# A change to a kernel

A Trainium2 kernel in Tile. Each change is traced through the code before it is run; then its result is given, and at the end why.

## The inputs

From the reference program:

~~~python
D_MODEL = 1024
BATCH = 1
SEQ = 1024
DEPTH = 2
HEAD_DIM = 64
BLOCK = 128
DIFF_HEADS = 6
DIFF_QK_DIM = HEAD_DIM // 2
DIFF_V_DIM = HEAD_DIM
DIFF_WIDTH = DIFF_HEADS * DIFF_V_DIM
GMLP_GROUPS = 4
GMLP_GROUP_DIM = 64
GMLP_WIDTH = GMLP_GROUPS * GMLP_GROUP_DIM
CHUNK = 128
SWA_HEADS = 6
SWA_KV_HEADS = 2
SWA_GROUP = SWA_HEADS // SWA_KV_HEADS
SWA_WIDTH = SWA_HEADS * HEAD_DIM
WINDOW = 128
MIX_WIDTH = DIFF_WIDTH + GMLP_WIDTH + SWA_WIDTH
IN_SIZES = (DIFF_HEADS * 2 * DIFF_QK_DIM, DIFF_HEADS * 2 * DIFF_QK_DIM, DIFF_WIDTH,
            GMLP_WIDTH, GMLP_WIDTH,
            SWA_WIDTH, SWA_KV_HEADS * HEAD_DIM, SWA_KV_HEADS * HEAD_DIM)
IN_WIDTH = 384 + 384 + 384 + 256 + 256 + 384 + 128 + 128
D_FF = ((-(-8 * D_MODEL // 3) + 255) // 256) * 256
PLE_DIM = 256
N_ATTN_HEADS = DIFF_HEADS + SWA_HEADS
ALIBI_MAX_EXP = 8.0
EPS = 1e-6
NEG_INF = -1e30
kernel_name = 'hybrid_parallel_group_encoder_block'
_drawn_inputs = setup_inputs
def setup_inputs(seed: int = 0) -> dict:
    key = jax.random.key(seed)
    ks = jax.random.split(key, 24)
    def nrm(k, shape, scale):
        return jax.random.normal(k, shape, jnp.float32) * scale
    def gain(k, shape):
        return 1.0 + 0.05 * jax.random.normal(k, shape, jnp.float32)
    L = DEPTH
    return {
        'x': nrm(ks[0], (BATCH, SEQ, D_MODEL), 1.0),
        'p': nrm(ks[1], (DEPTH, BATCH, SEQ, PLE_DIM), 1.0),
        'g_pre_mix': gain(ks[2], (L, D_MODEL)),
        'w_in': nrm(ks[3], (L, D_MODEL, IN_WIDTH), D_MODEL ** -0.5),
        'lam_q1': nrm(ks[4], (L, DIFF_QK_DIM), 0.1),
        'lam_k1': nrm(ks[5], (L, DIFF_QK_DIM), 0.1),
        'lam_q2': nrm(ks[6], (L, DIFF_QK_DIM), 0.1),
        'lam_k2': nrm(ks[7], (L, DIFF_QK_DIM), 0.1),
        'g_diff_sub': gain(ks[8], (L, DIFF_V_DIM)),
        'gmlp_ln_g': gain(ks[9], (L, GMLP_WIDTH)),
        'gmlp_ln_b': nrm(ks[10], (L, GMLP_WIDTH), 0.02),
        'w_spatial': nrm(ks[11], (L, GMLP_GROUPS, CHUNK, CHUNK), CHUNK ** -0.5),
        'b_spatial': gain(ks[12], (L, GMLP_GROUPS, CHUNK)),
        'swa_sinks': nrm(ks[13], (L, SWA_HEADS), 0.5),
        'w_out': nrm(ks[14], (L, MIX_WIDTH, D_MODEL), MIX_WIDTH ** -0.5),
        'g_post_mix': gain(ks[15], (L, D_MODEL)),
        'g_pre_ffn': gain(ks[16], (L, D_MODEL)),
        'w_ffn_in': nrm(ks[17], (L, D_MODEL, 2 * D_FF), D_MODEL ** -0.5),
        'w_ffn_out': nrm(ks[18], (L, D_FF, D_MODEL), D_FF ** -0.5),
        'g_post_ffn': gain(ks[19], (L, D_MODEL)),
        'w_ple_up': nrm(ks[20], (L, PLE_DIM, D_MODEL), PLE_DIM ** -0.5),
        'w_ple_gate': nrm(ks[21], (L, D_MODEL, D_MODEL), D_MODEL ** -0.5),
        'g_ple_gate': gain(ks[22], (L, D_MODEL)),
        'g_ple_post': gain(ks[23], (L, D_MODEL)),
    }
def setup_inputs(seed=0):
    import zlib
    import numpy as np
    out = dict(_drawn_inputs(seed))
    spreads = {}
    factors = {'lam_q2': 7.857, 'gmlp_ln_b': 5.204, 'swa_sinks': 5.932, 'g_ple_gate': 4.39}
    for name, (base, spread) in spreads.items():
        noise = np.random.default_rng([zlib.crc32(name.encode()), seed]).standard_normal(out[name].shape)
        drawn = base * np.exp(spread * noise) if base else spread * noise
        out[name] = __import__('jax').numpy.asarray(drawn.astype(out[name].dtype))
    for name, factor in factors.items():
        out[name] = (out[name] * factor).astype(out[name].dtype)
    return out
~~~

## The kernel

This version passes the check below. Parts that the changes do not touch are left out, as marked.

~~~python
import math
from contextlib import ExitStack
import numpy as np
import concourse.bass as bass
import concourse.tile as tile
from concourse import mybir
from concourse.masks import make_identity
from concourse._compat import with_exitstack
F32 = mybir.dt.float32
F32R = mybir.dt.float32r
F16 = mybir.dt.float16
BF16 = mybir.dt.bfloat16
I32 = mybir.dt.int32
AF = mybir.ActivationFunctionType
ALU = mybir.AluOpType
AX = mybir.AxisListType
P = 128
DM = 1024
S = 1024
NT = S // P
KT = DM // P
DEPTH = 2
HD = 64
DH = 6
SH = 6
GROUPS = 4
DFF = 2816
ND = DFF // P
PLE = 256
EPS = 1e-6
BIG = 1e32
HUGE = 3.0e38
C_AQ, C_AK, C_AV, C_BU, C_BV, C_CQ, C_CK, C_CV = 0, 384, 768, 1152, 1408, 1664, 2048, 2176
SLOPES = [float(np.exp2(np.float32(-8.0) * np.float32(k) / np.float32(12.0))) for k in range(1, 13)]
SWA_SLOPES, DIFF_SLOPES = SLOPES[:SH], SLOPES[SH:]
SCORE_BANKS = (0, 2)
PROJ_BANKS = (5, 6, 7)
AV_BANKS = (6, 7)
PT_BANKS = (4, 5)
FILL = "q03RrQ21"
FILL_FIRST = 5
STACK_AT = {11: (2,), 20: (3, 4, 5)}
WIDE_P = set(range(2, 28, 3)) | set(range(28, 38))
MIX_LAG = 3
GAINS_AT = 44
WO_AT = 37
BUFS = {"W": 6, "F": 2, "raw": 2, "A": 7, "P": 4, "PT": 3, "G": 2, "O": 3, "lay": 1}
# ... lines 48 to 55 left out
):
    nc = tc.nc
    sb = ctx.enter_context(tc.tile_pool(name="sb", bufs=1))
    psp = ctx.enter_context(tc.tile_pool(name="ps", bufs=1, space=bass.MemoryType.PSUM))
    drp = ctx.enter_context(tc.tile_pool(name="dr", bufs=1, space=bass.MemoryType.DRAM))
    uid = [0]
    def nm(s):
        uid[0] += 1
        return f"{s}_{uid[0]}"
    def new(tag, shape, dt=F32):
        return sb.tile(shape, dt, tag=tag, name=nm(tag), bufs=BUFS[tag])
    def stat(k):
        if spos[0] + k > 256:
            spos[0] = 0
        spos[0] += k
        return stats[:, spos[0] - k : spos[0]]
    banks = psp.tile([P, 8, 512], F32, name="banks")
    stamp, held = list(range(8)), set()
    def pick(starts, width, hold):
        ok = [i for i in starts if not held & set(range(i, i + width))]
        i = min(ok, key=lambda j: max(stamp[j : j + width]))
        for j in range(i, i + width):
            stamp[j] = max(stamp) + 1
            if hold:
                held.add(j)
        return i
    def pbank2(hold=False):
        i = pick(SCORE_BANKS, 2, hold)
        return banks[:, i : i + 2]
    def pbank(among=range(4, 8), hold=False):
        i = pick(among, 1, hold)
        b = banks[:, i]
        bank_of[id(b)] = (i, b)
        return b
    bank_of = {}
    def pfree(b):
        i = bank_of[id(b)][0]
        held.discard(i)
        stamp[i] = max(stamp) + 1
    def region(dt=F32):
        return new("A", [P, 4, 1024], dt)
    def rows_regions():
        a = [region(), region()]
        def row(t):
            return a[t // 4][:, t % 4]
        row.a = a
        return row
    def x_regions():
        x = [[region(F32R) for _ in range(2)] for _ in range(2)]
        return x, lambda t: (x[t // 4][0][:, t % 4], x[t // 4][1][:, t % 4])
    stats = sb.tile([P, 256], F32, name="stats")
    spos = [0]
    ident = sb.tile([P, P], F32, name="ident")
    make_identity(nc, ident)
    neghalf = sb.tile([P, 8], F32, name="neghalf")
    nc.vector.memset(neghalf, -0.5)
    dist = sb.tile([P, 1920], F16, name="dist")
    wtab = sb.tile([P, 384], BF16, name="wtab")
    qscale = sb.tile([P, 8], F32, name="qscale")
# ... lines 115 to 119 left out
    x1_d = [[drp.tile([P, DM], F32, name=f"x1_{l}_{t}") for t in range(NT)] for l in range(DEPTH)]
    x3_d = [[drp.tile([P, DM], F32, name=f"x3_{l}_{t}") for t in range(NT)] for l in range(DEPTH - 1)]
    e_d = [[drp.tile([P, DM], F32, name=f"e_{l}_{t}") for t in range(NT)] for l in range(DEPTH)]
    f_d = [[drp.tile([P, 2, 512], F32, name=f"f_{l}_{d}") for d in range(ND)] for l in range(DEPTH)]
    pre_d = [[drp.tile([P, 2, S], F32, name=f"pre_{l}_{b}") for b in range(6)] for l in range(DEPTH)]
    def x_src(l, t):
        return x[0, t * P : (t + 1) * P, :] if l == 0 else x3_d[l - 1][t]
    def split(hi, lo, src, eng):
        nc.scalar.activation(hi, src, AF.Copy)
        eng.tensor_tensor(lo, src, hi.bitcast(F32), op=ALU.subtract)
    def pair(tag):
        if tag in "WF":
            w = new(tag, [P, 2, 1024], F32R)
            return w[:, 0], w[:, 1]
        return new(tag, [P, 1024], F32R), new(tag, [P, 1024], F32R)
    def unit(tag, pieces, eng=nc.vector, r=None, w=None):
        r = new("raw", [P, 1024]) if r is None else r
        for view, src in pieces(r):
            nc.sync.dma_start(view, src)
        w = pair(tag) if w is None else w
        split(w[0], w[1], r, eng)
        return w
    def cols_unit(tag, w, c0, eng=nc.vector):
        return unit(tag, lambda r: [(r.rearrange("p (k c) -> p k c", c=P),
                                     w[:, c0 : c0 + P].rearrange("(k p) c -> p k c", p=P))], eng)
    def rows_unit(tag, w, k, eng=nc.vector, r=None, to=None):
        return unit(tag, lambda r: [(r, w[k * P : (k + 1) * P, :])], eng, r, to)
    def rstd(ss, k, n):
        v = stat(k)
        nc.vector.tensor_scalar(v, ss, 1.0 / n, EPS, op0=ALU.mult, op1=ALU.add)
        r = stat(k)
        nc.gpsimd.tensor_tensor(r, v, neghalf[:, :k], op=ALU.pow)
        return r
    def norm(dst, src, junk, g):
        ss = stat(1)
        nc.scalar.activation(junk, src, AF.Square, accum_out=ss)
        r = rstd(ss, 1, DM)
        nc.vector.scalar_tensor_tensor(dst, src, r, g, op0=ALU.mult, op1=ALU.mult)
    def transposes(src, hf):
        pt = pbank()
        for j in range(4):
            c = (hf * 4 + j) * P
            nc.tensor.transpose(pt[:, j * P : (j + 1) * P], src[:, c : c + P], ident)
        return pt
    def to_X(src, dst):
        for hf in range(2):
            pt = transposes(src, hf)
            hi = dst[0][:, hf * 512 : (hf + 1) * 512]
            nc.scalar.activation(hi, pt, AF.Copy)
            nc.vector.tensor_tensor(dst[1][:, hf * 512 : (hf + 1) * 512], pt, hi.bitcast(F32), op=ALU.subtract)
    def gain(tag, g, l, t=None):
        t = new(tag, [P, DM]) if t is None else t
        nc.sync.dma_start(t, g[l : l + 1, :].to_broadcast([P, DM]))
        return t
    def rows_step(ps, x, units, k, halves=(0, 1)):
        for a, b in ((0, 0), (0, 1), (1, 0)):
            for hf in halves:
                nc.tensor.matmul(ps[:, hf], x[a][:, k * P : (k + 1) * P], units[k][b][:, hf * 512 : (hf + 1) * 512],
                                 start=(k == 0 and a == 0 and b == 0), stop=(k == len(units) - 1 and a == 1))
    def rows_mm(units, x):
        done = {}
        def get(t):
            if t not in done:
                done[t] = pbank2()
                for k in range(len(units)):
                    rows_step(done[t], x(t), units, k)
            return done[t]
        return get
    def cols_mm(po, w, half):
        for k in range(KT):
            for a, b in ((0, 0), (0, 1), (1, 0)):
                nc.tensor.matmul(po, w[a][:, k * P : (k + 1) * P],
                                 X[half][b][:, :, k * P : (k + 1) * P],
                                 start=(k == 0 and a == 0 and b == 0), stop=(k == KT - 1 and a == 1))
    def ple_prep(l, tags):
        pT = [pair("P") for _ in range(2)]
        for hf in range(2):
# ... lines 197 to 210 left out
    def ple_up(l, t, wup, pT, tag):
        ev = new(tag, [P, 2, 512])
        for hf in range(2):
            pe = pbank()
            for k in range(2):
                for a, b in ((0, 0), (0, 1), (1, 0)):
                    nc.tensor.matmul(pe, pT[k][a][:, t * P : (t + 1) * P], wup[k][b][:, hf * 512 : (hf + 1) * 512],
                                     start=(k == 0 and a == 0 and b == 0), stop=(k == 1 and a == 1))
            nc.scalar.activation(ev[:, hf], pe, AF.Copy)
        nc.sync.dma_start(e_d[l][t], ev)
    def load_wb(l, k):
        win = w_in[l]
        rows = slice(k * P, (k + 1) * P)
        return unit("W" if k < 6 else "F", lambda r: [
            (r[:, 0:384], win[rows, C_AV : C_AV + 384]),
            (r[:, 384:512], win[rows, C_CV : C_CV + 128]),
            (r[:, 512:1024], win[rows, C_BU : C_BU + 512])])
    T = rows_regions()
# ... lines 229 to 249 left out
    for l in range(DEPTH):
        lam_init = 0.8 - 0.6 * math.exp(-0.3 * l)
        win = w_in[l]
        lay = sb.tile([P, 288], F32, tag="lay", name=nm("lay"), bufs=BUFS["lay"])
# ... lines 254 to 275 left out
        nc.sync.dma_start(lng, gmlp_ln_g[l : l + 1, :].to_broadcast([P, 256]))
        nc.sync.dma_start(lnb, gmlp_ln_b[l : l + 1, :].to_broadcast([P, 256]))
        pw = pbank()
        for g in range(GROUPS):
            nc.tensor.transpose(pw[:, g * P : (g + 1) * P], wsr[:, g * P : (g + 1) * P], ident)
        nc.scalar.activation(wsT, pw, AF.Copy)
        wb = wb if l == 0 else []
        while len(wb) < KT:
            wb.append(load_wb(l, len(wb)))
        bmm = rows_mm(wb, xt)
        V = region()
        def vt(t, c0, n):
            c0 += (t % 2) * 512
            return V[:, t // 2, c0 : c0 + n]
        for t in range(NT):
            ps = bmm(t)
            nc.scalar.activation(vt(t, 0, 512), ps[:, 0], AF.Copy)
            nc.scalar.activation(T(t)[:, 384:640], ps[:, 1, 0:256], AF.Copy)
            bs, mv = stat(6), stat(2)
            nc.vector.bn_stats(bs, ps[:, 1, 256:512])
            nc.vector.bn_aggr(mv, bs)
            r = rstd_var(nc, stat, neghalf, mv[:, 1:2])
            vn = T(t)[:, 640:896]
            nc.vector.tensor_scalar(vn, ps[:, 1, 256:512], mv[:, 0:1], r, op0=ALU.subtract, op1=ALU.mult)
            nc.vector.tensor_tensor(vn, vn, lng, op=ALU.mult)
            nc.vector.tensor_tensor(vn, vn, lnb, op=ALU.add)
        def proj_qk(j, qk, tag):
            w = cols_unit(tag, win, (C_AQ, C_AK)[qk] + j * P)
            for hf in range(2):
                ps = pbank(PROJ_BANKS)
                cols_mm(ps, w, hf)
                st = new("G", [P, 2, 512], F32R)
                hi, lo = st[:, 0], st[:, 1]
                if qk == 0:
                    sc = qscale[:, j : j + 1]
                    nc.scalar.activation(hi, ps, AF.Copy, scale=sc)
                    nc.vector.scalar_tensor_tensor(lo, ps, sc, hi.bitcast(F32), op0=ALU.mult, op1=ALU.subtract)
                else:
                    nc.scalar.activation(hi, ps, AF.Copy)
                    nc.vector.tensor_tensor(lo, ps, hi.bitcast(F32), op=ALU.subtract)
                nc.sync.dma_start(pre_d[l][2 * j + qk][:, :, hf * 512 : (hf + 1) * 512], st.bitcast(F32))
                yield
        def c_view(t, b):
            return T(t)[:, 640 + P * b : 768 + P * b]
        ck = []
        def proj_c(b):
            if b < 3:
                def pieces(r):
                    rv = r.rearrange("p (k c) -> p k c", c=P)
                    return [(rv[:, :, 64 * g : 64 * g + 64],
                             win[:, C_CQ + 64 * (b + 3 * g) : C_CQ + 64 * (b + 3 * g) + 64]
                             .rearrange("(k p) c -> p k c", p=P)) for g in range(2)]
                w = unit("F", pieces, nc.vector)
            else:
                w = cols_unit("F", win, C_CK)
            for hf in range(2):
                ps = pbank(PROJ_BANKS)
                cols_mm(ps, w, hf)
                if b < 3:
                    nc.scalar.activation(T.a[hf][:, :, 640 + P * b : 768 + P * b],
                                         ps.rearrange("p (t c) -> p t c", c=P),
                                         AF.Copy, scale=qscale[:, 4 + b : 5 + b])
                else:
                    if hf == 0:
                        ck.append(new("W", [P, 2, S])[:, 0])
                    nc.scalar.activation(ck[0][:, hf * 512 : (hf + 1) * 512], ps, AF.Copy)
                yield
        def swa(t, b):
            k0, k1 = max(0, t - 1), min(NT, t + 2)
# ... lines 345 to 356 left out
            for g in range(2):
# ... lines 358 to 360 left out
                nc.vector.tensor_tensor_reduce(pg, sc[:, :n], wtab[:, off : off + n], SWA_SLOPES[h],
                                               nsink[:, h : h + 1], ALU.add, ALU.min, nmx[:, g : g + 1])
                nc.scalar.activation(pg, pg, AF.Exp, bias=nmx[:, g : g + 1], scale=-1.0, accum_out=ssum[:, g : g + 1])
            es = stat(2)
            nc.vector.tensor_tensor(es, nmx, sinks[:, b : b + 4 : 3], op=ALU.add)
            nc.scalar.activation(es, es, AF.Exp)
            yield
            po = pbank(AV_BANKS, hold=True)
            for g in range(2):
                pt = pbank(PT_BANKS)
                for j in range(nk):
                    nc.tensor.transpose(pt[:, j * P : (j + 1) * P], pr[:, g, j * P : (j + 1) * P], ident)
                pT_ = new("PT", [P, 512])
                nc.scalar.activation(pT_[:, :n], pt[:, :n], AF.Copy)
                for j in range(nk):
                    nc.tensor.matmul(po[64 * g : 64 * g + 64, 0:P],
                                     vt(k0 + j, 384 + 64 * g, 64), pT_[:, j * P : (j + 1) * P],
                                     start=(j == 0), stop=(j == nk - 1))
            nc.vector.tensor_tensor(ssum, ssum, es, op=ALU.add)
            rd = stat(2)
            nc.vector.reciprocal(rd, ssum)
            oT = new("O", [P, P])
            nc.scalar.activation(oT, po[:, 0:P], AF.Copy)
            pb = po[:, 256:384]
            nc.tensor.transpose(pb, oT, ident)
            nc.vector.tensor_tensor(c_view(t, b).rearrange("p (g d) -> p g d", g=2), pb.rearrange("p (g d) -> p g d", g=2),
                                    rd.unsqueeze(2).to_broadcast([P, 2, 64]), op=ALU.mult)
            pfree(po)
            yield
        late = []
        def stack(h, c):
            if h >= 4:
                if c == 0:
                    late.append(region(F32R))
                dst = late[-1][:, 2 * c : 2 * c + 2]
            else:
                dst = new("W", [P, 2, S], F32R)
            b0 = (h % 2) * 64 + c * 32
            for qk in range(2):
                base = pre_d[l][2 * (h // 2) + qk][b0 : b0 + 32]
                for i2 in range(2):
                    src = bass.AP(base.tensor, base.offset + (0 if qk == 0 else S * i2),
                                  [[S if qk == 0 else 0, 2], [2 * S, 32], [1, S]])
                    nc.sync.dma_start(dst[64 * i2 : 64 * i2 + 64, qk].bitcast(F32), src)
            return dst
        def diff(h, t, slots, i):
            nmx, s = stat(2), stat(2)
            if i not in WIDE_P:
                pr = [new("P", [P, 1024]) for _ in range(2)]
            else:
                pw = new("W", [P, 2, 1024])
                pr = [pw[:, 0], pw[:, 1]]
            for c in range(2):
# ... lines 414 to 418 left out
                nc.vector.tensor_tensor_reduce(pc, sc.rearrange("p a b -> p (a b)"),
                                               dist[:, 896 - 128 * t : 1920 - 128 * t], DIFF_SLOPES[h], HUGE,
                                               ALU.add, ALU.min, nmx[:, c : c + 1])
                nc.scalar.activation(pc, pc, AF.Exp, bias=nmx[:, c : c + 1], scale=-1.0, accum_out=s[:, c : c + 1])
            yield
            r = stat(2)
            nc.vector.reciprocal(r, s)
            cc = stat(1)
            nc.vector.tensor_scalar(cc, r[:, 1:2], s[:, 0:1], nlam, op0=ALU.mult, op1=ALU.mult)
            if i % 2:
                nc.gpsimd.tensor_scalar(pr[1], pr[1], cc, 1.0, op0=ALU.mult, op1=ALU.mult)
                nc.gpsimd.tensor_tensor(pr[0], pr[0], pr[1], op=ALU.add)
            else:
                nc.vector.scalar_tensor_tensor(pr[0], pr[1], cc, pr[0], op0=ALU.mult, op1=ALU.add)
            po = pbank(AV_BANKS, hold=True)
            for hf in range(2):
                pt = pbank(PT_BANKS)
                for j in range(4):
                    c0 = (hf * 4 + j) * P
                    nc.tensor.transpose(pt[:, j * P : (j + 1) * P], pr[0][:, c0 : c0 + P], ident)
                pT_ = new("PT", [P, 512])
                nc.scalar.activation(pT_, pt, AF.Copy)
                for j in range(4):
                    kt = hf * 4 + j
# ... lines 443 to 445 left out
            oT = new("O", [P, P])
            (nc.scalar.copy if i > 40 else nc.vector.tensor_copy)(oT, po[:, 0:P])
            pb = po[:, 256:384]
            nc.tensor.transpose(pb, oT, ident)
            y = T(t)[:, 64 * h : 64 * h + 64]
            if i < 32:
                nc.scalar.activation(y, pb[:, 0:64], AF.Copy, scale=r[:, 0:1])
            else:
                nc.vector.tensor_scalar(y, pb[:, 0:64], r[:, 0:1], None, op0=ALU.mult)
            nc.vector.scalar_tensor_tensor(y, pb[:, 64:128], r[:, 0:1], y, op0=ALU.mult, op1=ALU.add)
            pfree(po)
            yield
        def diff_norm(t):
            ya = T(t)[:, 0:384].rearrange("p (h d) -> p h d", d=64)
            sq = new("PT", [P, 512])
            sv = sq[:, :384].rearrange("p (h d) -> p h d", d=64)
            nc.scalar.activation(sv, ya, AF.Square)
            ss = stat(6)
            nc.vector.tensor_reduce(ss, sv, axis=AX.X, op=ALU.add)
            r = rstd(ss, 6, 64)
            nc.vector.tensor_tensor(sv, ya, r.unsqueeze(2).to_broadcast([P, 6, 64]), op=ALU.mult)
            nc.vector.tensor_tensor(ya, sv, gsub.unsqueeze(1).to_broadcast([P, 6, 64]), op=ALU.mult)
        wo, yT = [], []
        omm = rows_mm(wo, lambda t: (yT[0][:, t % 2 * 2], yT[0][:, t % 2 * 2 + 1]))
        HT1, HT2, B = [], [], {}
        def low(out, v, hi):
            nc.vector.tensor_tensor(out, v, hi.bitcast(F32), op=ALU.subtract)
        def bview(i):
            if i not in B:
                B[i] = region(F32R).rearrange("p (a h) c -> p a (h c)", a=2)
            return [B[i][:, a].rearrange("p (k s c) -> p s k c", k=4, c=P) for a in range(2)]
        def quarter(r, h):
            return r[:, h * 512 : (h + 1) * 512].rearrange("p (k c) -> p k c", c=P)
        def operand(i, s, x, y=None, op=None, eng=nc.vector):
            hi, lo = [v[:, s] for v in bview(i)]
            v = x
            if y is not None:
                v = new("PT", [P, 512]).rearrange("p (k c) -> p k c", c=P)
                eng.tensor_tensor(v, x, y, op=op)
            nc.scalar.activation(hi, v, AF.Copy)
            low(lo, v, hi)
        def first_operands(s):
            b11, b21 = quarter(HT1[0][:, s], 0), quarter(HT1[0][:, s], 1)
            operand(2, s, b11)
            operand(4, s, b21, b11, ALU.subtract, nc.gpsimd)
        def slice_operands(s):
            b11, b22 = quarter(HT1[0][:, s], 0), quarter(HT2[s], 1)
            operand(5, s, b22)
            operand(1, s, b11, b22, ALU.add, nc.vector if s == 3 else nc.gpsimd)
        def sums(s):
            operand(3, s, quarter(HT2[s], 0), quarter(HT2[s], 1), ALU.subtract)
            (nc.vector if s == 3 else nc.gpsimd).tensor_tensor(HT2[s], HT1[0][:, s], HT2[s], op=ALU.add)
        def last_operands():
            for i in (6, 7):
                for s in range(4):
                    operand(i, s, quarter(HT2[s], i - 6))
        def load_wo(n):
            for _ in range(min(n, KT - len(wo))):
                k = len(wo)
                if k < 5:
                    wo.append(rows_unit("F" if k < 2 else "W", w_out[l], k, nc.gpsimd))
                else:
                    wo.append(unit("W", lambda r: [(r[64 * g : 64 * g + 64],
                                                       w_out[l, 640 + 64 * (k - 5) + 192 * g :
                                                             704 + 64 * (k - 5) + 192 * g, :]) for g in range(2)], nc.gpsimd))
        def mix_out(t):
            load_wo(KT)
            diff_norm(t)
            yield
            if t == 0:
                yT.append(region(F32R))
            to_X(T(t), (yT[0][:, t % 2 * 2], yT[0][:, t % 2 * 2 + 1]))
            yield
            ps = omm(t)
            norm(T(t), ps.rearrange("p a b -> p (a b)"), T(t), gpm)
            xr = new("P" if t < 4 else "raw", [P, DM])
            nc.sync.dma_start(xr, x_src(l, t))
            nc.gpsimd.tensor_tensor(T(t), T(t), xr, op=ALU.add)
            nc.sync.dma_start(x1_d[l][t], T(t))
            norm(T(t), T(t), xr, gpf)
            yield
            if t == 0:
                HT1.append(region())
            if t >= 4:
                HT2.append(new("P", [P, DM]))
            if t == 7:
                for s in range(3):
                    sums(s)
            h = HT1[0][:, t] if t < 4 else HT2[t - 4]
            for hf in range(2):
                nc.scalar.activation(h[:, hf * 512 : (hf + 1) * 512], transposes(T(t), hf), AF.Copy)
            if t >= 4:
                first_operands(t - 4)
                slice_operands(t - 4)
            if t == 7:
                sums(3)
                last_operands()
            yield
        mix_step = skew(mix_out, NT, (2, 1, 0, -1))
        def chain(gens):
            for g in gens:
                yield from g
        def gmlp():
            for g in range(GROUPS):
                for hf in range(2):
                    pv = pbank()[:, 0:256].rearrange("p (t c) -> p t c", c=64)
                    nc.tensor.matmul(pv, wsT[:, g * P : (g + 1) * P], T.a[hf][:, :, 640 + 64 * g : 704 + 64 * g],
                                     start=True, stop=True)
                    ub = T.a[hf][:, :, 384 + 64 * g : 448 + 64 * g]
                    nc.vector.scalar_tensor_tensor(ub, pv, bsp[:, g : g + 1], ub, op0=ALU.add, op1=ALU.mult)
            yield
        for _ in chain((proj_qk(0, 0, "W"), proj_qk(0, 1, "W"), gmlp())):
            pass
        slots = {h: [stack(h, 0), stack(h, 1)] for h in range(2)}
        fill = chain([(proj_c(int(c)) if c in "0123" else proj_qk(1 + "qrQR".index(c) // 2, "qrQR".index(c) % 2, "F"))
                      for c in FILL])
        for _ in range(FILL_FIRST):
            next(fill)
        seq = [(h, t) for h in (0, 1, 2, 3) for t in range(NT)]
        seq += [(h, t) for t in range(NT) for h in (4, 5)]
        pend, spend = [], []
        ns, nf = 0, FILL_FIRST
        for i in range(len(seq) + 2):
            if i < len(seq):
# ... lines 570 to 572 left out
                if i == GAINS_AT:
                    gpm = gain("G", g_post_mix, l)
                    gpf = gain("G", g_pre_ffn, l)
                g = diff(h, t, slots[h], i)
                next(g)
                pend.append((g, h, t))
                if i >= WO_AT:
                    load_wo(1)
                while nf < min(16, FILL_FIRST + 0.558 * (i + 1)):
                    next(fill)
                    nf += 1
                while ns < min(24, 0.629 * (i - 5)):
                    sg = swa(ns % 8, [int(f) for f in FILL if f in "012"][ns // 8])
                    next(sg)
                    spend.append(sg)
                    ns += 1
            while len(spend) > (1 if ns < 24 else 0):
                next(spend.pop(0))
            while pend and (len(pend) > 1 or i >= len(seq) + (len(pend) < 2)):
                g, h, t = pend.pop(0)
                next(g)
                if h == 5 and t >= MIX_LAG:
                    next(mix_step, None)
                if i >= len(seq):
                    break
        for _ in mix_step:
            pass
        wfi, wfo = w_ffn_in[l], w_ffn_out[l]
        def ffn_weights(d):
            R = new("F", [P, 2, 2, 512])
            for j in range(2):
                nc.sync.dma_start(R[:, j].rearrange("p h (k c) -> p (h k) c", c=P),
                                  wfi[:, j * DFF + d * P : j * DFF + (d + 1) * P].rearrange("(k p) c -> p k c", p=P))
            Sa, Sd, S1 = new("G", [P, 2, 512]), new("G", [P, 2, 512]), new("PT", [P, 512])
            H4, L4, M4 = [new("W", [P, 4, 512], F32R) for _ in range(3)]
            M2 = new("raw", [P, 2, 512], F32R)
            nc.gpsimd.tensor_tensor(Sa, R[:, :, 0], R[:, :, 1], op=ALU.add)
            nc.scalar.activation(H4[:, 0:2], Sa, AF.Copy)
            nc.scalar.activation(M4[:, 3], R[:, 1, 1], AF.Copy)
            nc.scalar.activation(M4[:, 2], R[:, 0, 0], AF.Copy)
            nc.gpsimd.tensor_tensor(S1, R[:, 0, 0], R[:, 1, 1], op=ALU.add)
            nc.gpsimd.tensor_tensor(Sd, R[:, 0], R[:, 1], op=ALU.subtract)
            nc.scalar.activation(M4[:, 1], S1, AF.Copy)
            nc.scalar.activation(H4[:, 2:4], Sd, AF.Copy)
            low(L4[:, 0:2], Sa, H4[:, 0:2])
            low(M2[:, 1], R[:, 1, 1], M4[:, 3])
            low(M2[:, 0], R[:, 0, 0], M4[:, 2])
            low(M4[:, 0], S1, M4[:, 1])
            low(L4[:, 2:4], Sd, H4[:, 2:4])
            return {1: (M4[:, 1], M4[:, 0]), 2: (H4[:, 1], L4[:, 1]), 3: (M4[:, 2], M2[:, 0]), 4: (M4[:, 3], M2[:, 1]),
                    5: (H4[:, 0], L4[:, 0]), 6: (H4[:, 2], L4[:, 2]), 7: (H4[:, 3], L4[:, 3])}
        def product(w, i):
            bank = pbank(range(8), hold=True)
            for k in range(4):
                for a, b in ((0, 0), (0, 1), (1, 0)):
                    nc.tensor.matmul(bank, w[i][a][:, k * P : (k + 1) * P], B[i][:, b, k * 512 : (k + 1) * 512],
                                     start=k == 0 and a + b == 0, stop=k == 3 and a == 1)
            return bank
        def ffn_in(d):
            w = ffn_weights(d)
            g, u = new("P", [P, 2, 512]), new("P", [P, 2, 512])
            m2 = product(w, 2)
            nc.scalar.activation(u[:, 0], m2, AF.Copy)
            pfree(m2)
            m4 = product(w, 4)
            m1 = product(w, 1)
            nc.scalar.activation(g[:, 0], m1, AF.Copy)
            pfree(m1)
            nc.gpsimd.tensor_tensor(u[:, 1], g[:, 0], u[:, 0], op=ALU.subtract)
            m3 = product(w, 3)
            nc.vector.tensor_tensor(g[:, 0], m4, g[:, 0], op=ALU.add)
            nc.vector.tensor_tensor(u[:, 0], m4, u[:, 0], op=ALU.add)
            pfree(m4)
            nc.scalar.activation(g[:, 1], m3, AF.Copy)
            pfree(m3)
            nc.gpsimd.tensor_tensor(u[:, 1], u[:, 1], g[:, 1], op=ALU.add)
            m5 = product(w, 5)
            nc.vector.tensor_tensor(g[:, 0], g[:, 0], m5, op=ALU.subtract)
            nc.vector.tensor_tensor(g[:, 1], m5, g[:, 1], op=ALU.add)
            pfree(m5)
            nc.scalar.activation(g[:, 1], g[:, 1], AF.Silu)
            m6 = product(w, 6)
            nc.vector.tensor_tensor(u[:, 1], u[:, 1], m6, op=ALU.subtract)
            pfree(m6)
            nc.vector.tensor_tensor(g[:, 1], g[:, 1], u[:, 1], op=ALU.mult)
            m7 = product(w, 7)
            nc.vector.tensor_tensor(g[:, 0], m7, g[:, 0], op=ALU.add)
            pfree(m7)
            nc.scalar.activation(g[:, 0], g[:, 0], AF.Silu)
            nc.vector.tensor_tensor(g[:, 0], g[:, 0], u[:, 0], op=ALU.mult)
            nc.sync.dma_start(f_d[l][d], g)
        for d in range(ND):
            ffn_in(d)
        T = rows_regions()
        for c in range(ND // 2):
            if l > 0:
                if c == 1:
                    up = ple_prep(l, "GG")
                if 2 <= c < 2 + NT:
                    ple_up(l, c - 2, *up, "G")
            ds = (2 * c, 2 * c + 1)
            fs = [unit("FW"[c % 2], lambda r: [(r, f_d[l][d].rearrange("p a c -> p (a c)"))]) for d in ds]
            ws = [rows_unit("W", wfo, d) for d in ds]
            for t in range(NT):
                for hf in range(2):
                    po = pbank(range(8))
                    for i in range(2):
                        for a, b in ((0, 0), (0, 1), (1, 0)):
                            nc.tensor.matmul(po, fs[i][a][:, t * P : (t + 1) * P], ws[i][b][:, hf * 512 : (hf + 1) * 512],
                                             start=(i == 0 and a == 0 and b == 0), stop=(i == 1 and a == 1))
                    acc = T(t)[:, hf * 512 : (hf + 1) * 512]
                    if c == 0:
                        nc.scalar.activation(acc, po, AF.Copy)
                    else:
                        nc.vector.tensor_tensor(acc, po, acc, op=ALU.add)
        X, xt = x_regions()
        gv = region()
        gpo = gain("G", g_post_ffn, l)
        gpg = gain("G", g_ple_gate, l)
        gpp = gain(None, g_ple_post, l, gv[:, 0])
        gnx = gain(None, g_pre_mix, l + 1, gv[:, 1]) if l + 1 < DEPTH else None
        wg = [rows_unit("W" if k < 6 else "F", w_ple_gate[l], k, nc.gpsimd) for k in range(KT)]
        gmm = rows_mm(wg, xt)
        def ple_tail(t):
            e, eg, y = gv[:, 1], new("G", [P, DM]), new("P", [P, DM])
            nc.sync.dma_start(e, e_d[l][t])
            nc.gpsimd.tensor_tensor(eg, e, gpp, op=ALU.mult)
            ps = pbank2()
            ss = stat(2)
            for hf in range(2):
                cols = slice(hf * 512, (hf + 1) * 512)
                for k in range(KT):
                    rows_step(ps, xt(t), wg, k, (hf,))
                sg, junk = new("PT", [P, 512]), new("PT", [P, 512])
                nc.scalar.activation(sg, ps[:, hf], AF.Sigmoid)
                nc.vector.tensor_tensor(junk, sg, e[:, cols], op=ALU.mult)
                nc.scalar.activation(junk, junk, AF.Square, accum_out=ss[:, hf : hf + 1])
                nc.vector.tensor_tensor(y[:, cols], sg, eg[:, cols], op=ALU.mult)
            sm = stat(1)
            nc.vector.tensor_tensor(sm, ss[:, 0:1], ss[:, 1:2], op=ALU.add)
            r = rstd(sm, 1, DM)
            for hf in range(2):
                cols = slice(hf * 512, (hf + 1) * 512)
                nc.vector.scalar_tensor_tensor(y[:, cols], y[:, cols], r, T(t)[:, cols], op0=ALU.mult, op1=ALU.add)
                nc.sync.dma_start(out[0, t * P : (t + 1) * P, cols], y[:, cols])
        def ple(t):
            junk = new("PT", [P, DM], BF16)
            norm(T(t), T(t), junk, gpo)
            xr = gv[:, 2]
            nc.sync.dma_start(xr, x1_d[l][t])
            nc.gpsimd.tensor_tensor(T(t), T(t), xr, op=ALU.add)
            h1 = new("P", [P, DM])
            norm(h1, T(t), h1, gpg)
            yield
            to_X(h1, xt(t))
            yield
            if l + 1 == DEPTH and t + 1 == NT:
                ple_tail(t)
                yield
                yield
            ps = gmm(t)
            sg = new("P", [P, DM])
            nc.scalar.activation(sg, ps.rearrange("p a b -> p (a b)"), AF.Sigmoid)
            er = gv[:, 3]
            nc.sync.dma_start(er, e_d[l][t])
            nc.vector.tensor_tensor(sg, sg, er, op=ALU.mult)
            norm(sg, sg, er, gpp)
            nc.vector.tensor_tensor(T(t), T(t), sg, op=ALU.add)
            if l + 1 < DEPTH:
                nc.sync.dma_start(x3_d[l][t], T(t))
                h2 = new("P", [P, DM])
                norm(h2, T(t), h2, gnx)
            else:
                nc.sync.dma_start(out[0, t * P : (t + 1) * P, :], T(t))
            yield
            if l + 1 < DEPTH:
                to_X(h2, xt(t))
            yield
        for _ in skew(ple, NT, (2, 1, 0, -1)):
            pass
def skew(fn, n, leads):
    gens = [fn(i) for i in range(n)]
    for s in range(-max(leads), n - min(leads)):
        for d in leads:
            if 0 <= s + d < n:
                next(gens[s + d])
        yield
def rstd_var(nc, stat, neghalf, var):
    v = stat(1)
    nc.vector.tensor_scalar(v, var, EPS, None, op0=ALU.add)
    r = stat(1)
    nc.gpsimd.tensor_tensor(r, v, neghalf[:, :1], op=ALU.pow)
    return r
_INS = ["x", "p", "g_pre_mix", "w_in", "lam_q1", "lam_k1", "lam_q2", "lam_k2", "g_diff_sub",
        "gmlp_ln_g", "gmlp_ln_b", "w_spatial", "b_spatial", "swa_sinks", "w_out", "g_post_mix",
        "g_pre_ffn", "w_ffn_in", "w_ffn_out", "g_post_ffn", "w_ple_up", "w_ple_gate",
        "g_ple_gate", "g_ple_post"]
_OUTS = [((1, 1024, 1024), "float32")]
def kernel(**inputs):
# ... lines 772 to 778 left out
    for name in _INS:
        a = _np.ascontiguousarray(inputs[name])
        arrays[f"in_{name}_dram"] = a
        args.append(nc.dram_tensor(f"in_{name}_dram", a.shape, _mybir.dt.from_np(a.dtype), kind="ExternalInput").ap())
    for i, (shape, dtype) in enumerate(_OUTS):
        dt = _mybir.dt.from_np(_np.dtype(dtype))
        args.append(nc.dram_tensor(f"out_{i}_dram", shape, dt, kind="ExternalOutput").ap())
# ... lines 786 to 791 left out
~~~

## The check

Each version is built for the chip and then run in the instruction-level simulator with its race detector on. The run must end, and the outputs must be finite and agree with the reference within bounds. A version can fail by a data race, a semaphore race, a deadlock, NaN or inf, wrong values, a read of memory that it has not written, or a refusal by the build. The simulator fills memory that was never written with NaN and refuses most reads of bytes that still belong to an earlier tile. Tile gives a tile its slot at its first write; tiles of one tag take their slots in the order in which the code first writes them, while other ready work may be reordered; a deadlock over slots is found when the kernel is built.

## Change 1, to the kernel above

~~~diff
--- before.py
+++ after.py
@@ -467,7 +467,7 @@
             nc.vector.tensor_tensor(ya, sv, gsub.unsqueeze(1).to_broadcast([P, 6, 64]), op=ALU.mult)
         wo, yT = [], []
         omm = rows_mm(wo, lambda t: (yT[0][:, t % 2 * 2], yT[0][:, t % 2 * 2 + 1]))
-        HT1, HT2, B = [], [], {}
+        B = {}
         def low(out, v, hi):
             nc.vector.tensor_tensor(out, v, hi.bitcast(F32), op=ALU.subtract)
         def bview(i):
@@ -476,29 +476,22 @@
             return [B[i][:, a].rearrange("p (k s c) -> p s k c", k=4, c=P) for a in range(2)]
         def quarter(r, h):
             return r[:, h * 512 : (h + 1) * 512].rearrange("p (k c) -> p k c", c=P)
-        def operand(i, s, x, y=None, op=None, eng=nc.vector):
-            hi, lo = [v[:, s] for v in bview(i)]
-            v = x
-            if y is not None:
-                v = new("PT", [P, 512]).rearrange("p (k c) -> p k c", c=P)
-                eng.tensor_tensor(v, x, y, op=op)
+        def operand(i, s, v):
+            hi, lo = [b[:, s] for b in bview(i)]
             nc.scalar.activation(hi, v, AF.Copy)
             low(lo, v, hi)
-        def first_operands(s):
-            b11, b21 = quarter(HT1[0][:, s], 0), quarter(HT1[0][:, s], 1)
-            operand(2, s, b11)
-            operand(4, s, b21, b11, ALU.subtract, nc.gpsimd)
-        def slice_operands(s):
-            b11, b22 = quarter(HT1[0][:, s], 0), quarter(HT2[s], 1)
-            operand(5, s, b22)
-            operand(1, s, b11, b22, ALU.add, nc.vector if s == 3 else nc.gpsimd)
+        def quarters(r, s, h):
+            return r[:, s : s + 2, h * 512 : (h + 1) * 512].rearrange("p s (k c) -> p s k c", c=P)
+        def wide_operand(i, v):
+            for s in (0, 2):
+                hi, lo = [b[:, s : s + 2] for b in bview(i)]
+                nc.scalar.activation(hi, v(s), AF.Copy)
+                low(lo, v(s), hi)
         def sums(s):
-            operand(3, s, quarter(HT2[s], 0), quarter(HT2[s], 1), ALU.subtract)
-            (nc.vector if s == 3 else nc.gpsimd).tensor_tensor(HT2[s], HT1[0][:, s], HT2[s], op=ALU.add)
-        def last_operands():
-            for i in (6, 7):
-                for s in range(4):
-                    operand(i, s, quarter(HT2[s], i - 6))
+            b11, b12, b22 = quarter(T(s), 0), quarter(T(s + 4), 0), quarter(T(s + 4), 1)
+            nc.vector.tensor_tensor(b11, b12, b11, op=ALU.subtract)
+            nc.vector.tensor_tensor(b12, b22, b12, op=ALU.subtract)
+            nc.vector.tensor_tensor(b22, b22, b11, op=ALU.subtract)
         def load_wo(n):
             for _ in range(min(n, KT - len(wo))):
                 k = len(wo)
@@ -516,30 +509,31 @@
                 yT.append(region(F32R))
             to_X(T(t), (yT[0][:, t % 2 * 2], yT[0][:, t % 2 * 2 + 1]))
             yield
+            xr = new("P", [P, DM])
+            nc.sync.dma_start(xr, x_src(l, t))
             ps = omm(t)
             norm(T(t), ps.rearrange("p a b -> p (a b)"), T(t), gpm)
-            xr = new("P" if t < 4 else "raw", [P, DM])
-            nc.sync.dma_start(xr, x_src(l, t))
-            nc.gpsimd.tensor_tensor(T(t), T(t), xr, op=ALU.add)
+            nc.vector.tensor_tensor(T(t), T(t), xr, op=ALU.add)
             nc.sync.dma_start(x1_d[l][t], T(t))
-            norm(T(t), T(t), xr, gpf)
-            yield
-            if t == 0:
-                HT1.append(region())
+            norm(xr, T(t), new("PT", [P, DM], BF16), gpf)
+            yield
+            for hf in range(2):
+                pt = transposes(xr, hf)
+                v = pt.rearrange("p (k c) -> p k c", c=P)
+                if t < 4 and hf == 0:
+                    operand(1, t, v)
+                if 2 <= t < 4 and hf == 1:
+                    operand(2, t, v)
+                if t >= 4 and hf == 1:
+                    operand(3, t - 4, v)
+                nc.scalar.activation(T(t)[:, hf * 512 : (hf + 1) * 512], pt, AF.Copy)
+            if t == 2:
+                wide = T.a[0][:, 0:2, 512:1024].rearrange("p s (k c) -> p s k c", c=P)
+                hi, lo = [b[:, 0:2] for b in bview(2)]
+                nc.scalar.activation(hi, wide, AF.Copy)
+                low(lo, wide, hi)
             if t >= 4:
-                HT2.append(new("P", [P, DM]))
-            if t == 7:
-                for s in range(3):
-                    sums(s)
-            h = HT1[0][:, t] if t < 4 else HT2[t - 4]
-            for hf in range(2):
-                nc.scalar.activation(h[:, hf * 512 : (hf + 1) * 512], transposes(T(t), hf), AF.Copy)
-            if t >= 4:
-                first_operands(t - 4)
-                slice_operands(t - 4)
-            if t == 7:
-                sums(3)
-                last_operands()
+                sums(t - 4)
             yield
         mix_step = skew(mix_out, NT, (2, 1, 0, -1))
         def chain(gens):
@@ -595,32 +589,42 @@
                     next(mix_step, None)
                 if i >= len(seq):
                     break
+        wfi, wfo = w_ffn_in[l], w_ffn_out[l]
+        early = region(F32R)
+        ew = []
+        for d in range(2):
+            r = new("raw", [P, 1024])
+            nc.sync.dma_start(r.rearrange("p (k c) -> p k c", c=P),
+                              wfi[:, d * P : (d + 1) * P].rearrange("(k p) c -> p k c", p=P))
+            split(early[:, 2 * d], early[:, 2 * d + 1], r, nc.vector)
+            ew.append({i: [early[:, 2 * d + a, (i - 1) * 512 : i * 512] for a in range(2)] for i in (1, 2)})
         for _ in mix_step:
             pass
-        wfi, wfo = w_ffn_in[l], w_ffn_out[l]
         def ffn_weights(d):
             R = new("F", [P, 2, 2, 512])
             for j in range(2):
                 nc.sync.dma_start(R[:, j].rearrange("p h (k c) -> p (h k) c", c=P),
                                   wfi[:, j * DFF + d * P : j * DFF + (d + 1) * P].rearrange("(k p) c -> p k c", p=P))
-            Sa, Sd, S1 = new("G", [P, 2, 512]), new("G", [P, 2, 512]), new("PT", [P, 512])
-            H4, L4, M4 = [new("W", [P, 4, 512], F32R) for _ in range(3)]
-            M2 = new("raw", [P, 2, 512], F32R)
-            nc.gpsimd.tensor_tensor(Sa, R[:, :, 0], R[:, :, 1], op=ALU.add)
-            nc.scalar.activation(H4[:, 0:2], Sa, AF.Copy)
-            nc.scalar.activation(M4[:, 3], R[:, 1, 1], AF.Copy)
-            nc.scalar.activation(M4[:, 2], R[:, 0, 0], AF.Copy)
-            nc.gpsimd.tensor_tensor(S1, R[:, 0, 0], R[:, 1, 1], op=ALU.add)
-            nc.gpsimd.tensor_tensor(Sd, R[:, 0], R[:, 1], op=ALU.subtract)
-            nc.scalar.activation(M4[:, 1], S1, AF.Copy)
-            nc.scalar.activation(H4[:, 2:4], Sd, AF.Copy)
-            low(L4[:, 0:2], Sa, H4[:, 0:2])
-            low(M2[:, 1], R[:, 1, 1], M4[:, 3])
-            low(M2[:, 0], R[:, 0, 0], M4[:, 2])
-            low(M4[:, 0], S1, M4[:, 1])
-            low(L4[:, 2:4], Sd, H4[:, 2:4])
-            return {1: (M4[:, 1], M4[:, 0]), 2: (H4[:, 1], L4[:, 1]), 3: (M4[:, 2], M2[:, 0]), 4: (M4[:, 3], M2[:, 1]),
-                    5: (H4[:, 0], L4[:, 0]), 6: (H4[:, 2], L4[:, 2]), 7: (H4[:, 3], L4[:, 3])}
+            a11, a12, a21, a22 = R[:, 0, 0], R[:, 0, 1], R[:, 1, 0], R[:, 1, 1]
+            w = ew[d] if d < 2 else {}
+            if d >= 2:
+                W = new("W", [P, 2, 2, 512], F32R)
+                split(W[:, 0], W[:, 1], R[:, 0], nc.vector)
+                w = {i: [W[:, a, i - 1] for a in range(2)] for i in (1, 2)}
+            sums = [new("G", [P, 2, 512]) for _ in range(2)]
+            s1, s2, s3, s4 = sums[0][:, 0], sums[0][:, 1], sums[1][:, 0], sums[1][:, 1]
+            nc.vector.tensor_tensor(s1, a21, a22, op=ALU.add)
+            nc.vector.tensor_tensor(s2, s1, a11, op=ALU.subtract)
+            nc.vector.tensor_tensor(s4, a12, s2, op=ALU.subtract)
+            nc.vector.tensor_tensor(s3, a11, a21, op=ALU.subtract)
+            for v, ids in ((sums[1], (7, 3)), (sums[0], (5, 6))):
+                W = new("W", [P, 2, 2, 512], F32R)
+                split(W[:, 0], W[:, 1], v, nc.vector)
+                w.update({i: [W[:, a, n] for a in range(2)] for n, i in enumerate(ids)})
+            M = new("raw", [P, 2, 512], F32R)
+            split(M[:, 0], M[:, 1], a22, nc.vector)
+            w[4] = [M[:, a] for a in range(2)]
+            return w
         def product(w, i):
             bank = pbank(range(8), hold=True)
             for k in range(4):
@@ -629,40 +633,61 @@
                                      start=k == 0 and a + b == 0, stop=k == 3 and a == 1)
             return bank
         def ffn_in(d):
-            w = ffn_weights(d)
+            w = ew[d] if d < 2 else ffn_weights(d)
             g, u = new("P", [P, 2, 512]), new("P", [P, 2, 512])
-            m2 = product(w, 2)
-            nc.scalar.activation(u[:, 0], m2, AF.Copy)
-            pfree(m2)
-            m4 = product(w, 4)
-            m1 = product(w, 1)
-            nc.scalar.activation(g[:, 0], m1, AF.Copy)
-            pfree(m1)
-            nc.gpsimd.tensor_tensor(u[:, 1], g[:, 0], u[:, 0], op=ALU.subtract)
-            m3 = product(w, 3)
-            nc.vector.tensor_tensor(g[:, 0], m4, g[:, 0], op=ALU.add)
-            nc.vector.tensor_tensor(u[:, 0], m4, u[:, 0], op=ALU.add)
-            pfree(m4)
-            nc.scalar.activation(g[:, 1], m3, AF.Copy)
-            pfree(m3)
-            nc.gpsimd.tensor_tensor(u[:, 1], u[:, 1], g[:, 1], op=ALU.add)
-            m5 = product(w, 5)
-            nc.vector.tensor_tensor(g[:, 0], g[:, 0], m5, op=ALU.subtract)
-            nc.vector.tensor_tensor(g[:, 1], m5, g[:, 1], op=ALU.add)
-            pfree(m5)
+            p1 = product(w, 1)
+            nc.scalar.activation(u[:, 0], p1, AF.Copy)
+            pfree(p1)
+            p2 = product(w, 2)
+            nc.vector.tensor_tensor(g[:, 0], p2, u[:, 0], op=ALU.add)
+            pfree(p2)
+            nc.scalar.activation(g[:, 0], g[:, 0], AF.Silu)
+            yield
+            if d < 2:
+                w = ffn_weights(d)
+            p3 = product(w, 3)
+            yield
+            p5 = product(w, 5)
+            yield
+            p6 = product(w, 6)
+            nc.vector.tensor_tensor(u[:, 0], p6, u[:, 0], op=ALU.add)
+            pfree(p6)
+            nc.vector.tensor_tensor(g[:, 1], p5, u[:, 0], op=ALU.add)
+            nc.vector.tensor_tensor(g[:, 1], p3, g[:, 1], op=ALU.add)
+            pfree(p3)
             nc.scalar.activation(g[:, 1], g[:, 1], AF.Silu)
-            m6 = product(w, 6)
-            nc.vector.tensor_tensor(u[:, 1], u[:, 1], m6, op=ALU.subtract)
-            pfree(m6)
+            p7 = product(w, 7)
+            nc.vector.tensor_tensor(u[:, 0], p7, u[:, 0], op=ALU.add)
+            pfree(p7)
+            nc.vector.tensor_tensor(u[:, 1], p5, u[:, 0], op=ALU.add)
+            pfree(p5)
             nc.vector.tensor_tensor(g[:, 1], g[:, 1], u[:, 1], op=ALU.mult)
-            m7 = product(w, 7)
-            nc.vector.tensor_tensor(g[:, 0], m7, g[:, 0], op=ALU.add)
-            pfree(m7)
-            nc.scalar.activation(g[:, 0], g[:, 0], AF.Silu)
+            p4 = product(w, 4)
+            nc.vector.tensor_tensor(u[:, 0], u[:, 0], p4, op=ALU.subtract)
+            pfree(p4)
             nc.vector.tensor_tensor(g[:, 0], g[:, 0], u[:, 0], op=ALU.mult)
             nc.sync.dma_start(f_d[l][d], g)
-        for d in range(ND):
-            ffn_in(d)
+            yield
+        gens = [ffn_in(0), ffn_in(1)]
+        for g in gens:
+            next(g)
+        wide_operand(5, lambda s: quarters(T.a[0], s, 0))
+        for g in gens:
+            next(g)
+        wide_operand(6, lambda s: quarters(T.a[1], s, 1))
+        t4 = new("W", [P, 4, 512])
+        for s in (0, 2):
+            nc.vector.tensor_tensor(t4[:, s : s + 2].rearrange("p s (k c) -> p s k c", c=P), quarters(T.a[1], s, 1),
+                                    quarters(T.a[0], s, 1), op=ALU.subtract)
+        for g in gens:
+            next(g)
+        wide_operand(7, lambda s: quarters(T.a[1], s, 0))
+        wide_operand(4, lambda s: quarters(t4, s, 0))
+        for g in gens:
+            next(g)
+        for d in range(2, ND):
+            for _ in ffn_in(d):
+                pass
         T = rows_regions()
         for c in range(ND // 2):
             if l > 0:
~~~

### Trace

1. The diff, in order.
 (a) `HT1`, `HT2` and three helpers go; `operand` loses its temporary; `quarters` and `wide_operand` appear; `sums(s)` works in place on `T`.
 (b) `mix_out`: `xr` always has tag "P", loads before `omm`, becomes the norm's destination, and stage 4 copies transposes back into `T(t)`.
 (c) `early`, a tag "A" region, holds split gate weights for d = 0, 1, using two "raw" tiles.
 (d) `ffn_weights`: new sums on G, up to three W tiles, one raw.
 (e) `ffn_in` is a generator with four yields; d = 0 and 1 interleave with operands 5, 6, 7, 4; `t4` takes a W tile.

2. Algebra of the weights. `R[:, j, h]` has j = gate/up and h = half of K, so a11, a12 are gate and a21, a22 are up. The code gives s1 = a21+a22, s2 = s1−a11, s4 = a12−s2, s3 = a11−a21. `((sums[1], (7, 3)), (sums[0], (5, 6)))` maps 7→s3, 3→s4, 5→s1, 6→s2; `w[4]` is a22. For d < 2, `early[:, 2 * d + a, (i - 1) * 512 : i * 512]` cuts eight K blocks into four and four, which are a11 and a12.

3. Algebra of the activations. After stage 4, `T(s)` is b11|b21 for s < 4 and `T(s+4)` is b12|b22. `sums` writes, in order, b11 := b12−b11 (t1), b12 := b22−b12 (t3), b22 := b22−b11, the new b11 (t2). Thus `T.a[0]` holds t1|b21 and `T.a[1]` holds t3|t2. `wide_operand(5)` reads `T.a[0]` half 0 = t1; 6 reads `T.a[1]` half 1 = t2; 7 reads its half 0 = t3; `t4` = t2−b21. All match Winograd's form.

4. Outputs. g0 = p2+p1 is c11. u0 = p6+p1; g1 = p5+u0+p3 = c12. u0 += p7 gives U3; u1 = p5+u0 = c22; u0 −= p4 = c21. The gate second half multiplies u1, the first multiplies u0. p5 is still held for its second use, since `pfree(p5)` follows `u[:, 1]`. The values are right, and both halves of `g` are written before `f_d`.

5. Does each operand exist in full before it is read? B1: `operand(1, t, v)` for t = 0..3. B2: slices 2, 3 from PSUM, slices 0, 1 at t = 2 from `T.a[0][:, 0:2, 512:1024]`, whose copies were issued in stage 4 of t = 0 and 1. B3: t = 4..7, slice t−4. Does `sums(0)` at t = 4 destroy b11 too soon? B1 took it from PSUM, and the second half of `T(0)` stays untouched until `t4` reads it. The layout "p (k s c)" of `bview` agrees with `product`'s `k * 512` slices. No unwritten read.

6. Slots of tag A (7). During attention T takes 2, V 1, `late` 2. X's four are finished with the projections; two of them go to `late`. `yT` (step s = −1) and B1 (s = 1) make 7. `early` comes after the loop, when V and both `late` regions have had their last reads in program order. B2 (s = 3) and B3 (s = 5) take the other two. Live: T2, `yT`, B1, `early`, B2, B3 = 7. B5 takes `yT`, last read by `omm(7)`. B6 takes `early`: its last readers are p1, p2 of d = 0, 1 in the first `next`. B7 takes `T.a[0]`: last read is `t4`, traced before `wide_operand(7)`. B4 takes `T.a[1]`: last read is the second half of `wide_operand(7)`; B4's source is `t4` in W. All seven B then stay, with nothing else in A until the next `rows_regions`. It closes exactly.

7. Tag P (4), with `xr` now living from stage 3 to stage 4 of the next step. The mix steps run at i = 40, 42, 44 (s = 0, xr(0)), 46 (s = 1, xr(1)), then 49 (s = 2). For i ≥ 38 each diff takes two P. Order: pr44, xr(0), pr45, pr46, xr(1), pr47, xr(2). At pr46: xr(0) 1, pr45 2, one free; pr46's second tile must wait. Can it wait for ever? It can take the slot of `pr[1]` of diff 45, released by `nc.gpsimd.tensor_tensor(pr[0], pr[0], pr[1], ...)`, which is traced after diff 46's first part.

8. Does diff 45's second part need anything from diff 46? It uses banks 4 to 7, PT, O, V and its own stats. The lines of diff's score step are left out, but `SCORE_BANKS` keeps scores at 0 to 3, and the combine takes no PSUM at all. No later P tile precedes it. It is ready work that may pass the blocked write. Then xr(1) takes `pr[0]` of diff 45, after its transposes. pr47: one slot from xr(0), freed by stage 4 at s = 1; the other from diff 46's combine, likewise independent. xr(2) takes the slot freed by diff 46's `pr[0]`. From s = 3 only two `xr` are live at once. No cycle.

9. Other tags at the FFN start. P: g, u for d = 0, 1 make 4, with all `xr` finished; d = 2 waits for the `f_d` stores. W: wo's six end with `omm(7)`; two tiles for each of d = 0, 1 make 4, `t4` is the fifth. Raw: `M` for d = 0, 1 is 2, and no other raw tile comes until d = 2, after p4 of d = 0. G: two sums per d, finished by their splits; gpm and gpf ended at t = 7. F: R(0), R(1). Every wait points to earlier work. Tile sizes: W stays 8 KiB, PT 2 KiB (1024 BF16), G, P and raw 4 KiB, so no tag grows.

10. PSUM. Held at most: p3, p5 of both d = 4 banks, plus one of p6, p7, p4. `pick` over eight always finds one, and all are freed by the fourth `next`. Each `product` starts its own bank with one `start` and ends with `stop`, so no group loses its bits to another: the Trainium skill's PSUM page says a first matmul clears the whole bank in its quadrants. Stage 4 has ScalarE and VectorE read one bank in turn; Tile's bank tracking orders them.

11. Legality. VectorE takes at most one PSUM tensor here: `low(lo, v, hi)` has v in PSUM, hi in SBUF; `p6` with `u`, `p5` with `u` likewise. No GpSimd touches PSUM. Wide views [P, 2, 4, 128] have three free dims; the scalar-operand page of the Trainium skill names three 3-D patterns for tensor_tensor, and partitions are counted apart, so they fit. Matmul operands `early`, W, M and B are all F32R, written by `split` or `activation`.

12. Names and generators. The local `sums` in `ffn_weights` does not disturb the outer function used by `mix_out`. `ffn_in` yields four times and gets four `next` calls; for d ≥ 2 the loop drains it. `T` is rebound only after all of these have ended. `x1_d` is stored from `T(t)` before stage 4 overwrites it, a dependence on the same tile that Tile tracks.

13. Weighing. No fault was found. The riskiest new access is pr46's second tile with xr(0) still held; the combine of diff 45, which needs nothing of diff 46, closes it. Next is B7 on `T.a[0]`, closed by `t4` coming first. The remaining doubt is builder behaviour on P. The forecast is a pass.

Verdict before the run: it passes the check (chance of passing: 83 in 100).

### Result

The version passed the check. It also gave the right result on a Trainium2 chip.

## Why change 1 passed

A near version deadlocked:

~~~text
DeadlockException: Deadlock detected!
Tile A_485_5222 (needed by I-5223, InstActivation from kernel.py::487) is waiting for a slot of tag 'A' of pool 'sb' (bufs=7); all of that tag's slots are held by A_1_183, A_2_184, A_433_4439, A_451_4707, A_458_4896, A_460_4902, A_472_5157.
Tile raw_493_5366 (needed by I-5367, InstActivation from kernel.py::128) is waiting for a slot of tag 'raw' of pool 'sb' (bufs=2); all of that tag's slots are held by raw_478_5177, raw_484_5207.
Tile F_505_5588 (needed by I-5589, InstDMACopy from kernel.py::608) is waiting for a slot of tag 'F' of pool 'sb' (bufs=2); all of that tag's slots are held by F_487_5348, F_496_5468.
[cut]
~~~

From that version to this one:

~~~diff
--- before.py
+++ after.py
@@ -481,18 +481,16 @@
             nc.scalar.activation(hi, v, AF.Copy)
             low(lo, v, hi)
-        def wide_operand(i, half, h):
+        def quarters(r, s, h):
+            return r[:, s : s + 2, h * 512 : (h + 1) * 512].rearrange("p s (k c) -> p s k c", c=P)
+        def wide_operand(i, v):
             for s in (0, 2):
-                v = T.a[half][:, s : s + 2, h * 512 : (h + 1) * 512].rearrange("p s (k c) -> p s k c", c=P)
                 hi, lo = [b[:, s : s + 2] for b in bview(i)]
-                nc.scalar.activation(hi, v, AF.Copy)
-                low(lo, v, hi)
+                nc.scalar.activation(hi, v(s), AF.Copy)
+                low(lo, v(s), hi)
         def sums(s):
-            b11, b21, b12, b22 = (quarter(T(s), 0), quarter(T(s), 1), quarter(T(s + 4), 0), quarter(T(s + 4), 1))
-            t1 = new("PT", [P, 512]).rearrange("p (k c) -> p k c", c=P)
-            nc.vector.tensor_tensor(t1, b12, b11, op=ALU.subtract)
-            operand(5, s, t1)
+            b11, b12, b22 = quarter(T(s), 0), quarter(T(s + 4), 0), quarter(T(s + 4), 1)
+            nc.vector.tensor_tensor(b11, b12, b11, op=ALU.subtract)
             nc.vector.tensor_tensor(b12, b22, b12, op=ALU.subtract)
-            nc.vector.tensor_tensor(b22, b22, t1, op=ALU.subtract)
-            nc.vector.tensor_tensor(b21, b22, b21, op=ALU.subtract)
+            nc.vector.tensor_tensor(b22, b22, b11, op=ALU.subtract)
         def load_wo(n):
             for _ in range(min(n, KT - len(wo))):
@@ -674,11 +672,16 @@
         for g in gens:
             next(g)
-        wide_operand(6, 1, 1)
+        wide_operand(5, lambda s: quarters(T.a[0], s, 0))
         for g in gens:
             next(g)
-        wide_operand(7, 1, 0)
+        wide_operand(6, lambda s: quarters(T.a[1], s, 1))
+        t4 = new("W", [P, 4, 512])
+        for s in (0, 2):
+            nc.vector.tensor_tensor(t4[:, s : s + 2].rearrange("p s (k c) -> p s k c", c=P), quarters(T.a[1], s, 1),
+                                    quarters(T.a[0], s, 1), op=ALU.subtract)
         for g in gens:
             next(g)
-        wide_operand(4, 0, 1)
+        wide_operand(7, lambda s: quarters(T.a[1], s, 0))
+        wide_operand(4, lambda s: quarters(t4, s, 0))
         for g in gens:
             next(g)
~~~

The tightest place is tag "A", with seven slots. By the time operand 7 is built, `T` holds two and five other operands hold the rest: operands 1, 2, 3, 5 and 6.

Operand 7 therefore needs a region of `T`. In this version `t4 = new("W", [P, 4, 512])` takes the difference of `quarters(T.a[1], s, 1)` and `quarters(T.a[0], s, 1)` before `wide_operand(7, ...)`. That is the last read of `T.a[0]`, so operand 7 gets its slot. After operand 7 has read `T.a[1]`, operand 4 gets that one and reads from `t4`.

The near version left its fourth difference in `b21`, inside `T.a[0]`, until `wide_operand(4, 0, 1)`, which came after `wide_operand(7, 1, 0)`. By the order of names, A_485 is operand 7: it follows raw_478 and raw_484, the `M` tiles of d = 0 and 1. A_1 and A_2 are `T`; A_433, A_451, A_458, A_460 and A_472 are likely operands 1, 2, 3, 5 and 6. A_2 is operand 7's own source, and A_1 waits for operand 4, whose own tile of tag "A" comes after operand 7's. The raw and F waits follow, because p4 needs operand 4.

The rule, that tiles of one tag take slots in code order, is in the check's text.

The trace in hindsight. Step 6 decided it: it gave every one of the seven slots an owner and closed operand 7 on `t4` being traced first, which is the point where the near version stuck. Steps 7 and 8 closed the other tight tag, P.

Step 11 is false in "written by `split` or `activation`": the low halves of `B` are written by `low`, a VectorE subtract into the same F32R region. Its conclusion on dtype stands.

The result settles step 13's doubt about P and step 11's pattern count, as the build accepted both. Step 8 rested on the left-out score lines of `diff` for the banks.

To carry over. When operands that all stay live replace the regions they are built from, list the owner of every slot at each new tile and find the last read of the region it must take. That read must not sit behind a later tile of the same tag.
